# A change to a kernel

A Trainium2 kernel in raw Bass. Each change is traced through the code before it is run; then its result is given, and at the end why.

## The inputs

From the reference program:

~~~python
D_MODEL = 2048
BATCH = 1
SEQ = 256
DEPTH = 2
PLE_DIM = 256
BLOCK_Q = 128
NORM_EPS = 1e-6
N_BRANCH = 3
BRANCH_W = D_MODEL // 2
SSM_GROUP = 16
SSM_STATE = 64
SSM_GROUPS = BRANCH_W // SSM_GROUP
DT_MIN = 1e-3
DT_MAX = 1e-1
MLA_NOPE = 128
MLA_ROPE = 64
MLA_V = 128
MLA_HEADS = BRANCH_W // MLA_V
MLA_Q_RANK = D_MODEL // 4
MLA_KV_RANK = D_MODEL // 4
ROPE_THETA = 10000.0
SB_HEAD_DIM = 128
SB_HEADS = BRANCH_W // SB_HEAD_DIM
N_SSM_IN = BRANCH_W
N_SB_IN = 3 * BRANCH_W
N_GATE_PATH = N_BRANCH * BRANCH_W
N_MERGE = N_BRANCH * D_MODEL
SPLIT_SIZES = (N_SSM_IN, MLA_Q_RANK, MLA_KV_RANK, MLA_ROPE, N_SB_IN, N_GATE_PATH, N_MERGE)
N_IN = N_SSM_IN + MLA_Q_RANK + MLA_KV_RANK + MLA_ROPE + N_SB_IN + N_GATE_PATH + N_MERGE
kernel_name = "hybrid_s5_mla_stickbreaking_gated_merge"
~~~

The reference program's inputs, by name, type and shape:

~~~text
x: float32 [1, 256, 2048]
p: float32 [2, 1, 256, 256]
ln_g: float32 [2, 2048]
w_in: float32 [2, 2048, 14400]
ssm_lam_re: float32 [2, 64, 64]
ssm_lam_im: float32 [2, 64, 64]
ssm_log_dt: float32 [2, 64]
ssm_b_re: float32 [2, 64, 64, 16]
ssm_b_im: float32 [2, 64, 64, 16]
ssm_c_re: float32 [2, 64, 16, 64]
ssm_c_im: float32 [2, 64, 16, 64]
ssm_d: float32 [2, 1024]
ssm_w_glu: float32 [2, 1024, 1024]
mla_g_q: float32 [2, 512]
mla_g_kv: float32 [2, 512]
mla_w_uq: float32 [2, 512, 1536]
mla_w_ukv: float32 [2, 512, 2048]
w_branch: float32 [2, 3, 1024, 2048]
w_out: float32 [2, 2048, 2048]
ple_g: float32 [2, 2048]
w_ple_gate: float32 [2, 2048, 2048]
w_ple_proj: float32 [2, 256, 2048]
final_g: float32 [2048]
~~~

## The kernel

This version passes the check below. Parts that the changes do not touch are left out, as marked.

~~~python
import numpy as np
import concourse.bass as bass
from concourse import mybir
from contextlib import ExitStack
SEQ, D, DEPTH, W = 256, 2048, 2, 1024
P, TOK = 128, SEQ // 128
KT = D // P
PLE, LAT, ROPE, HEADS, HD = 256, 512, 64, 8, 128
GROUP, STATE = 16, 64
NTILE = W // GROUP * STATE // P
QUADS = NTILE // 4
LEVELS = 8
# ... lines 13 to 17 left out
NB = 512
HB = 3 * HD
RING = 4
# ... lines 21 to 48 left out
def build(nc, x, p, ln_g, w_in, lam_re, lam_im, log_dt, b_re, b_im, c_re, c_im, d_skip, w_glu, g_q, g_kv, w_uq,
# ... lines 50 to 54 left out
    with ctx:
        def sb(name, shape, dt=f32):
            return ctx.enter_context(nc.sbuf_tensor(name, shape, dt))
        def sem(name):
            return ctx.enter_context(nc.semaphore(name))
        x_keep = nc.dram_tensor("x_keep", [SEQ, D], f32, kind="Internal").ap()
        raw = sb("raw", [P, RING, SLOT])
        w_hi = sb("w_hi", [P, RING, SLOT], f32r)
        w_lo = sb("w_lo", [P, RING, SLOT], f32r)
        hT_hi = sb("hT_hi", [P, KT, SEQ], f32r)
        hT_lo = sb("hT_lo", [P, KT, SEQ], f32r)
        yT_hi = sb("yT_hi", [P, 8, SEQ], f32r)
        yT_lo = sb("yT_lo", [P, 8, SEQ], f32r)
        ys = sb("ys", [P, TOK, 3, W])
        ys_flat = ys[:, :, :, :].rearrange("p t b w -> p (t b w)")
        xn = ys_flat[:, 0:TOK * D].rearrange("p (t d) -> p t d", t=TOK)
        junk = ys_flat[:, TOK * D:TOK * D + D]
        gate_ssm = sb("gate_ssm", [P, TOK, W])
        p_in = gate_ssm[:, :, 0:PLE]
        fin_g = gate_ssm[:, :, :].rearrange("p t w -> p (t w)")
# ... lines 75 to 80 stand in the diff
        mla_q = reg2[:, 0:3072].rearrange("p (t c) -> p t c", t=TOK)
        mla_kv = reg2[:, 3072:7168].rearrange("p (t c) -> p t c", t=TOK)
        kr = reg2[:, 7168:7296].rearrange("p (t c) -> p t c", t=TOK)
        rope_a = reg2[:, 7296:7552]
        rope_b = reg2[:, 7552:7808]
        rope_c = reg2[:, 7808:8064]
        gates = reg2[:, 0:6144].rearrange("p (t b w) -> p t b w", t=TOK, b=3)
        tab = reg2[:, 0:2048].rearrange("p (c n) -> p c n", c=2)
        tab4 = reg2[:, 0:2048].rearrange("p (c j t) -> p c j t", c=2, j=4)
        st = reg2[:, 2048:4096].rearrange("p (c n) -> p c n", c=2)
        pr1 = reg2[:, 4096:6144].rearrange("p (c n) -> p c n", c=2)
        pr2 = reg2[:, 6144:8192].rearrange("p (c n) -> p c n", c=2)
# ... lines 93 to 133 left out
        st_p = sb("st_p", [P, TOK, D // NB])
        st_r = sb("st_r", [P, 4])
        mx = sb("mx", [P, 2])
        nmx = sb("nmx", [P, 2])
# ... lines 138 to 143 stand in the diff
        raw_loaded = [sem(f"raw_loaded{i}") for i in range(RING)]
# ... lines 145 to 152 stand in the diff
        sq_done, ms_ready, root_ready, xn_ready = sem("sq_done"), sem("ms_ready"), sem("root_ready"), sem("xn_ready")
        dt_wide_ready, s5_cols_in, s5_lam_ready, s5_exp_ready = (sem(n) for n in (
            "dt_wide_ready", "s5_cols_in", "s5_lam_ready", "s5_exp_ready"))
        s5_ang_ready, s5_trig_ready, s5_prm_ready = sem("s5_ang_ready"), sem("s5_trig_ready"), sem("s5_prm_ready")
        lat_norm, kr_ready, kr_t, kr_out, mla_in = (sem(n) for n in (
            "lat_norm", "kr_ready", "kr_t", "kr_out", "mla_in"))
        h_static, h_qkT_in, h_qkT, h_scores, h_max, h_probs, h_pT_in, h_pT, h_o_in, h_o_out = (sem(n) for n in (
            "h_static", "h_qkT_in", "h_qkT", "h_scores", "h_max", "h_probs", "h_pT_in", "h_pT", "h_o_in", "h_o_out"))
        sb_soft, sb_arg = sem("sb_soft"), sem("sb_arg")
        silu_done, lat_sq, x_block = sem("silu_done"), sem("lat_sq"), sem("x_block")
        ys_ready = sem("ys_ready")
        q_ld, q_static, q_bb, q_T_in, q_T_out, q_bu, q_bu_used, q_h, q_y, q_y_out = (sem(n) for n in (
            "q_ld", "q_static", "q_bb", "q_T_in", "q_T_out", "q_bu", "q_bu_used", "q_h", "q_y", "q_y_out"))
        sig_ready, sig_used = sem("sig_ready"), sem("sig_used")
        gelu_ready, glu_sig, merged_ready = sem("gelu_ready"), sem("glu_sig"), sem("merged_ready")
        ple_sig = sem("ple_sig")
        layer_done, out_ready = sem("layer_done"), sem("out_ready")
        pe_mark, dve_mark = sem("pe_mark"), sem("dve_mark")
# ... lines 171 to 181 left out
            def clear(self):
                self.eng.sem_clear(self.s)
                self.n = 0
# ... lines 185 to 192 stand in the diff
                    sp.dma_start(g_rows[l * NG + at:l * NG + at + n, :],
                                 src[l, :].rearrange("(k p) -> k p", p=P)).then_inc(gains_in, 16)
            sp.dma_start(masks[:, :, :], masks_in).then_inc(consts_in, 16)
            sp.dma_start(rope_t[:, :, :, :], rope_in).then_inc(consts_in, 16)
            def slab(l, seg, j, it, per, dst, src):
                sp.wait_ge(lo_ready, l * SLABS + it * per + (SLAB0[seg] + j + 1))
                slot = (SLAB0[seg] + j) % RING
                sp.dma_start(dst(raw[:, slot, :]), src).then_inc(raw_loaded[slot], 16)
            def full(r):
# ... lines 202 to 204 left out
            def cols(w, l, k0, nk, c0, nc_):
                return w[ds(l, 1), k0 * P:(k0 + nk) * P, ds(c0, nc_)].rearrange("o (k p) n -> p (o k) n", p=P)
            with sp.Fori(0, DEPTH) as l:
                if True:
                    for c, lm in enumerate((lam_re, lam_im)):
                        sp.dma_start(lam_rows[:, c, :], lm[ds(l, 1), :, :].rearrange("o (j g) s -> (o j) (g s)", g=2))\
                          .then_inc(s5_rows_in, 16)
                    sp.dma_start(dt_rows[:, :], log_dt[ds(l, 1), :].rearrange("o (j g) -> (o j) g", g=2))\
                      .then_inc(s5_rows_in, 16)
# ... lines 214 to 220 stand in the diff
                for b in range(7):
                    w, c0 = (w_uq, b * NB) if b < 3 else (w_ukv, (b - 3) * NB)
                    for j in range(2):
                        slab(l, "lat", 2 + 2 * b + j, 0, 0, full, cols(w, l, 2 * j, 2, c0, NB))
                for seg, col in (("sb", COL_SB), ("gate", COL_GATE)):
                    with sp.Fori(0, HEADS // 2) as it:
                        for j in range(KT):
                            src = w_in[ds(l, 1), j * P:(j + 1) * P, col:col + 3 * W]
                            src = src.rearrange("o p (c n) -> (o p) c n", c=3)
                            slab(l, seg, j, it, 16, head_dst, src[:, :, ds(it * 2 * HD, 2 * HD)])
                def merge(br):
                    seg = f"merge{br}"
                    with sp.Fori(0 if br else 1, 4) as n:
                        for j in range(8):
                            if br and j == RING:
                                q = n + 4 * (2 - br)
                                sp.wait_ge(ys_ready, l * 4 + 2)
                                sp.wait_ge(q_T_out, l * QUADS + q + 1)
                                for c, bm in enumerate((b_re, b_im)):
                                    sp.dma_start(b_ld[:, c, :, :],
# ... lines 241 to 247 left out
                                sp.dma_start(d_q, d_skip[ds(l, 1), ds(q * P, P)].broadcast_to([P, P])).then_inc(q_ld, 16)
                            slab(l, seg, j + (0 if br else -12), n, 12, full,
                                 cols(w_in, l, 2 * j, 2, COL_MERGE + br * D + n * NB, NB))
                        for j in range(4):
                            src = w_branch[ds(l, 1), br, 2 * j * P:(2 * j + 2) * P, ds(n * NB, NB)]
# ... lines 253 to 260 left out
                for j in range(4):
                    src = w_branch[ds(l, 1), 0, 2 * j * P:(2 * j + 2) * P, 0:NB]
                    slab(l, "branch0", j, 0, 0, full, src.rearrange("o (k p) n -> p (o k) n", p=P))
                merge(0)
                sp.wait_ge(q_y_out, l * QUADS + QUADS)
                sp.wait_ge(x_kept, l * 16 + 16)
                sp.dma_start(xs, x_keep.rearrange("(t p) d -> p t d", p=P)).then_inc(x_back, 16)
# ... lines 268 to 271 left out
                sp.wait_ge(ys_ready, l * 4 + 4)
                sp.dma_start(p_in, p[ds(l, 1), 0, :, :].rearrange("o (t p) c -> p (o t) c", p=P)).then_inc(p_loaded, 16)
# ... lines 274 to 280 left out
            sp.wait_ge(tr_in, DEPTH * NSTEP)
            sp.dma_start(fin_g, final_g.rearrange("(o n) -> o n", o=1).broadcast_to([P, D])).then_inc(fin_g_in, 16)
            for t in range(TOK):
                sp.wait_ge(out_ready, t + 1)
                sp.dma_start(out[0, t * P:(t + 1) * P, :], xn[:, t, :]).then_inc(out_done, 16)
            sp.wait_ge(out_done, 16 * TOK)
        @block.gpsimd
        def _(pool):
            pool.sem_inc(lo_ready, RING)
            with pool.Fori(0, DEPTH) as l:
                def lows(g0, groups, n):
                    with pool.Fori(0, groups) as g:
                        for slot in range(RING):
                            i = l * SLABS + g * RING + (g0 * RING + slot)
                            pool.wait_ge(slab_used, i + 1)
# ... lines 296 to 304 left out
        def _(pe):
            pe.sem_inc(slab_used, RING)
            pe.sem_inc(block_out[0], 1)
            pe.sem_inc(block_out[1], 1)
            pe.sem_inc(tr_lo, 2)
            pe.sem_inc(h_o_out, 1)
            pe.wait_ge(consts_in, 48)
            pe.wait_ge(gains_in, 16 * 4 * DEPTH)
            nc.tensor.transpose(aux[:, 0, 0:DEPTH * NG], g_rows[:, :], ident[0:DEPTH * NG, 0:DEPTH * NG])\
              .then_inc(gains_t, 1)
            def products(l, seg, j, it, per, pair, ks, n, first, last, big=True):
                slot = (SLAB0[seg] + j) % RING
                hi, lo = (hT_hi, hT_lo) if big else (yT_hi, yT_lo)
                pe.wait_ge(lo_ready, l * SLABS + it * per + (SLAB0[seg] + j + 1 + RING))
                for i, k in enumerate(ks):
                    wh, wl = (w[:, slot, i * n:(i + 1) * n] for w in (w_hi, w_lo))
                    for t in range(TOK):
                        o = main[:, 2 * pair + t, 0:n]
                        a, b = (z[:, k, t * P:(t + 1) * P] for z in (hi, lo))
                        f, e = first and i == 0, last and i == len(ks) - 1
                        nc.tensor.matmul(o, a, wh, start=f, stop=False)
                        nc.tensor.matmul(o, a, wl, start=False, stop=False)
                        m = nc.tensor.matmul(o, b, wh, start=False, stop=e)
# ... lines 328 to 340 stand in the diff
                for b in range(2):
                    if j == 0:
                        pair_free(l, seg, it, b)
                    wh, wl = (w[:, slot, 0:2 * HB].rearrange("p (c n) -> p c n", c=3)[:, :, b * HD:(b + 1) * HD]
                              for w in (w_hi, w_lo))
                    for t in range(TOK):
                        o = main[:, 2 * b + t, 0:HB].rearrange("p (c n) -> p c n", c=3)
                        x_hi, x_lo = (z[:, j, t * P:(t + 1) * P] for z in (hT_hi, hT_lo))
                        nc.tensor.matmul(o, x_hi, wh, start=j == 0, stop=False)
                        nc.tensor.matmul(o, x_hi, wl, start=False, stop=False)
                        m = nc.tensor.matmul(o, x_lo, wh, start=False, stop=j == KT - 1)
                m.then_inc(slab_used, 1)
# ... lines 353 to 358 stand in the diff
                            m = nc.tensor.transpose(trb[:, n % 2, (2 * k + t) * P:(2 * k + t + 1) * P],
                                                    src(t)[:, (per * i + k) * P:(per * i + k + 1) * P], ident[:, :])
                    m.then_inc(tr_in, 1)
# ... lines 362 to 369 stand in the diff
                for c in range(2):
                    nc.tensor.transpose(aux[:, 0, c * NTILE:(c + 1) * NTILE], lam_rows[:, c, :],
# ... lines 372 to 392 stand in the diff
                    m = nc.tensor.transpose(aux[0:ROPE, 0, t * P:(t + 1) * P], kr[:, t, :], ident[:, :])
                m.then_inc(kr_t, 1)
                def head_transposes(n, rope):
# ... lines 396 to 427 left out
                for seg in ("sb", "gate"):
# ... lines 429 to 433 left out
                    with pe.Fori(0, HEADS // 2) as it:
                        for b in range(2):
# ... lines 436 to 445 left out
                                head_out(n, lambda t: mla_kv[:, t, ds(it * 4 * HD + (2 * b + 1) * HD, HD)])
                            else:
                                head_out(n, lambda t: ys[:, t, 2, ds(it * 2 * HD + b * HD, HD)])
# ... lines 449 to 454 stand in the diff
                        if j >= 8:
# ... lines 456 to 462 stand in the diff
                            for c in range(2):
                                nc.tensor.transpose(aux[:, 0, (2 + c) * P:(3 + c) * P],
                                                    bb[:, c, :, :].rearrange("p j h -> p (j h)"), ident[:, :])
# ... lines 466 to 473 stand in the diff
                                pe.wait_ge(q_bu_used, q * 2 + 1)
                            for c in range(2):
                                for i in range(2):
# ... lines 477 to 483 stand in the diff
                        pe.wait_ge(q_h, q + 1)
                        for t in range(TOK):
# ... lines 486 to 491 left out
                for br in (2, 1):
                    merge_step(br, 0, True)
                    with pe.Fori(1, 4) as n:
                        merge_step(br, n, False)
# ... lines 496 to 502 stand in the diff
                    pe.wait_ge(block_out[1 - b], l * PAIRS + (PAIR0["logit0"] + b + 1))
                    for j in range(4):
                        transposed(l, "glu", j + 1)
                        products(l, "glu", 4 * b + j, 0, 0, 1 - b, (2 * j, 2 * j + 1), NB, j == 0, j == 3, False)
                pe.wait_ge(block_out[1], l * PAIRS + (PAIR0["logit0"] + 2))
                for i in range(2):
                    pe.wait_ge(ys_ready, l * 4 + (3 + i))
                    transposes(l, "ys0", lambda t: ys[:, t, 0, :], 2, at=2 * i)
                for j in range(4):
                    transposed(l, "ys0", j + 1)
                    products(l, "branch0", j, 0, 0, 1, (2 * j, 2 * j + 1), NB, j == 0, j == 3, False)
# ... lines 514 to 534 stand in the diff
        def _(act):
            A = nc.scalar.activation
            chain = Chain(act, act_chain)
            def split(l, seg, j, it=0, per=0):
                at = SLAB0[seg] + j
                slot = at % RING
                n = 2 * HB if SLAB0["sb"] <= at < SLAB0["merge2"] and not (seg == "gate" and j >= per) else SLOT
                i = l * SLABS + it * per + at
                act.wait_ge(raw_loaded[slot], (l * (SLABS // RING) + it * (per // RING) + (at // RING + 1)) * 16)
                act.wait_ge(slab_used, i + 1)
                A(w_hi[:, slot, 0:n], raw[:, slot, 0:n], ACT.Copy).then_inc(hi_ready, 1)
            def splits(l, seg, a, b, it=0, per=0):
                for j in range(a, b):
                    split(l, seg, j, it, per)
            def squares(b):
                for t in range(TOK):
                    m = A(junk[:, t * NB:(t + 1) * NB], xs[:, t, ds(b * NB, NB)], ACT.Square,
                          accum_out=st_p[:, t, ds(b, 1)])
                m.then_inc(sq_done, 1)
            def root(value, at):
                act.wait_ge(ms_ready, value)
                A(st_r[:, at:at + 2], st_ss[:, at:at + 2], ACT.Sqrt).then_inc(root_ready, 1)
            def highs(l, seg, steps, dst, per=2, gain=None, k0=0):
                for i in range(steps):
                    n = STEP0[seg] + i
                    act.wait_ge(tr_in, l * NSTEP + (n + 1))
                    for k in range(per):
                        kk = k0 + per * i + k
# ... lines 563 to 570 stand in the diff
                splits(l, "proj", 0, RING)
                act.wait_ge(layer_done, l + 1)
                act.dma_start(x_keep.rearrange("(t p) d -> p t d", p=P), xs).then_inc(x_kept, 16)
                root(l * 4 + 1, 0)
                highs(l, "ln", 8, hT_hi, gain=0)
                splits(l, "proj", RING, 8)
                act.wait_ge(s5_lam_ready, l * 2 + 1)
                A(sm[:, 0, :], lam[:, 2, :], ACT.Exp).then_inc(s5_exp_ready, 1)
                splits(l, "proj", 8, 12)
                act.wait_ge(s5_lam_ready, l * 2 + 2)
                A(prm[:, 0, :], sm[:, 1, :], ACT.Exp).then_inc(s5_exp_ready, 1)
# ... lines 582 to 599 stand in the diff
                with act.Fori(0, HEADS // 2) as it:
                    for b in range(2):
                        n = l * 2 * HEADS + it * 2 + b
                        splits(l, "sb", 8 * b + 4, 8 * b + 5, it, 16)
                        act.wait_ge(h_qkT_in, n + 1)
                        A(qkT[:, 0:256], trb[:, 0, 0:256], ACT.Copy, scale=MLA_SCALE)
                        A(qkT[:, 256:512], trb[:, 0, 256:512], ACT.Copy)
                        A(qrT, trb[0:ROPE, 1, 0:256], ACT.Copy, scale=MLA_SCALE).then_inc(h_qkT, 1)
                        splits(l, "sb", 8 * b + 5, 8 * b + 8, it, 16)
                        act.wait_ge(h_max, l * HEADS + it * 2 + (b + 1))
                        A(s_b[:, 0:P], s_a[:, 0:P], ACT.Exp, bias=nmx[:, 0:1], accum_out=sums[:, 0:1])
                        A(s_b[:, P:384], s_a[:, P:384], ACT.Exp, bias=nmx[:, 1:2], accum_out=sums[:, 1:2])\
                            .then_inc(h_probs, 1)
                        splits(l, "sb", 8 * b + 8, 8 * b + 10, it, 16)
                        act.wait_ge(h_pT_in, n + 1)
                        A(pT, aux[:, 1, 0:384], ACT.Copy).then_inc(h_pT, 1)
                        splits(l, "sb", 8 * b + 10, 8 * b + 11, it, 16)
                        if b == 1:
                            act.wait_ge(slab_used, used(l, "sb", 15, it, 16))
                            A(sb_qk[:, :, ds(it * 2, 1), :].rearrange("p t o c -> p t (o c)"), main[:, 0:2, 0:256],
                              ACT.Copy)
                            A(ys[:, :, 2, ds(it * 256, HD)], main[:, 0:2, 256:384], ACT.Copy)\
                                .then_inc(block_out[0], 1)
                        splits(l, "sb", 8 * b + 11, 8 * b + 12, it, 16)
                with act.Fori(0, HEADS // 2) as it:
                    for b in range(2):
# ... lines 626 to 631 left out
                        A(qkT[:, 256:512], trb[:, 0, 256:512], ACT.Copy).then_inc(h_qkT, 1)
# ... lines 633 to 636 left out
                        A(s_a, s_b, ACT.Ln, bias=one[:, 0:1]).then_inc(sb_soft, 1)
                        splits(l, "gate", 8 * b + 7, 8 * b + 9, it, 16)
                        act.wait_ge(sb_arg, g + 1)
                        A(s_b, s_c, ACT.Exp).then_inc(h_probs, 1)
                        splits(l, "gate", 8 * b + 9, 8 * b + 11, it, 16)
                        act.wait_ge(h_pT_in, n + 1)
                        A(pT, aux[:, 1, 0:384], ACT.Copy).then_inc(h_pT, 1)
                        if b == 1:
                            act.wait_ge(slab_used, used(l, "gate", 15, it, 16))
                            A(gates[:, :, :, ds(it * 256, HD)],
                              main[:, 0:2, 0:HB].rearrange("p t (c n) -> p t c n", c=3), ACT.Copy)\
                                .then_inc(block_out[0], 1)
                        splits(l, "gate", 8 * b + 11, 8 * b + 12, it, 16)
                chain.clear()
                for b in range(2):
                    act.wait_ge(block_out[b], l * PAIRS + (PAIR0["gate"] + 5))
                A(gates[:, :, 2, :], gates[:, :, 2, :], ACT.Silu).then_inc(silu_done, 1)
                A(gates[:, :, 1, :], gates[:, :, 1, :], ACT.Silu).then_inc(silu_done, 1)
                A(gate_ssm[:, :, :], gates[:, :, 0, :], ACT.Silu).then_inc(silu_done, 1)
                def sigmoid(done, pair, dst, ready):
                    act.wait_ge(slab_used, done)
                    A(dst, main[:, 2 * pair:2 * pair + 2, :], ACT.Sigmoid).then_inc(ready, 1)
# ... lines 659 to 665 stand in the diff
                        for c in range(2):
                            for i in range(4):
                                A(bbT[:, c, i, :], aux[:, 0, (2 + c) * P:(3 + c) * P], ACT.Copy,
                                  scale=rowsel[:, i:i + 1])
                        for c in range(2):
                            for g in range(2):
                                s = slice(g * STATE, (g + 1) * STATE)
                                src = aux[s, 1, c * P:(c + 1) * P].rearrange("p (j g h) -> p j g h", j=4, g=2)
                                m = A(cbd[s, c, :, g * GROUP:(g + 1) * GROUP], src[:, :, g, :], ACT.Copy,
# ... lines 675 to 683 stand in the diff
                    sigmoid(used(l, seg, 7 + j0, n, 12), 0, sig, sig_ready)
                    act.wait_ge(sig_ready, l * 12 + n + (4 * (2 - br) + 1))
                    act.sem_inc(block_out[0], 1)
                    splits(l, seg, 12 + j0, 16 + j0, n, 12)
                for br in (2, 1):
                    merge_step(br, 0, True)
                    with act.Fori(1, 4) as n:
# ... lines 691 to 699 stand in the diff
                act.sem_inc(block_out[0], 1)
                for b in range(2):
                    splits(l, "glu", 4 * b + 4, 4 * b + 8)
                    act.wait_ge(glu_sig, (l * 2 + b) * 2 + 1)
                    sigmoid(used(l, "glu", 4 * b + 3), 1 - b, sig2, glu_sig)
                highs(l, "ys0", 4, yT_hi)
                splits(l, "branch0", 4, 8)
                with act.Fori(1, 4) as n:
                    merge_step(0, n, False, j0=-12)
                highs(l, "merged", 8, hT_hi)
                with act.Fori(0, 2) as it:
                    for b in range(2):
                        splits(l, "out", 8 * b + 4, 8 * b + 12, it, 16)
                        act.wait_ge(x_block, l * 8 + it * 2 + (b + 1))
# ... lines 714 to 726 stand in the diff
            root(DEPTH * 4 + 1, 0)
        @block.vector
        def _(dve):
            v = nc.vector
            chain = Chain(dve, dve_chain)
            dve.sem_inc(sq_done, 1)
            dve.sem_inc(sig_used, 1)
            dve.sem_inc(glu_sig, 1)
# ... lines 735 to 741 stand in the diff
            for i in range(4):
                chain(v.reduce_sum(rowsel[:, i:i + 1], ident[:, 32 * i:32 * i + 32], AX.X))
            dve.wait_ge(gains_t, 1)
# ... lines 745 to 747 left out
            def lows(l, seg, steps, hi, lo, per=2, gain=None, k0=0, at=0):
                for i in range(at, at + steps):
                    n = STEP0[seg] + i
                    dve.wait_ge(tr_hi, l * NSTEP + (n + 1))
                    for k in range(per):
                        kk = k0 + per * i + k
                        s = 1.0 if gain is None else gc[:, gain + per * i + k:gain + per * i + k + 1]
# ... lines 755 to 758 left out
            def mean_square(value, at, n):
                v.tensor_scalar(st_ss[:, at:at + 2], st_ss[:, at:at + 2], 1.0 / n, EPS, ALU.mult, ALU.add)\
                    .then_inc(ms_ready, 1)
                dve.wait_ge(root_ready, value)
                chain(v.reciprocal(st_r[:, at:at + 2], st_r[:, at:at + 2]))
            def norm(value, blocks):
# ... lines 765 to 773 stand in the diff
                tt = v.tensor_tensor
                dve.wait_ge(s5_cols_in, l + 1)
                chain(v.tensor_copy(lam[:, :, :].rearrange("p c j -> p (c j)"), aux[:, 0, 0:3 * NTILE]))
# ... lines 777 to 813 left out
            def rotary(x1, x2, t, heads):
                half = ROPE // 2
# ... lines 816 to 826 left out
            def quad(l, n, br, between):
# ... lines 828 to 869 left out
                for half in range(2):
                    s = slice(half * 512, half * 512 + 512)
                    cos, sin = (tab[:, z:z + 1, s].broadcast_to([P, 2, 512]) for z in range(2))
                    dve.wait_ge(q_bu, g * 2 + (half + 1))
# ... lines 874 to 900 left out
            def merged_block(l, br, n, done):
                dve.wait_ge(sig_ready, l * 12 + n + (4 * (2 - br) + 1))
                dve.wait_ge(slab_used, done)
                dst = merged[:, :, ds(n * NB, NB)]
                if br == 2:
                    chain(v.tensor_tensor(dst, sig, main[:, 2:4, :], ALU.mult))
                    dve.sem_inc(block_out[1], 1)
                else:
                    chain(v.tensor_tensor(sig, sig, main[:, 2:4, :], ALU.mult))
                    dve.sem_inc(block_out[1], 1)
# ... lines 911 to 914 left out
            def merge_step(l, br, n, first, j0=0):
                seg = f"merge{br}"
                if br:
                    quad(l, n, br, (lambda: lows(l, f"ys{br}", 4, yT_hi, yT_lo)) if first else None)
                merged_block(l, br, n, used(l, seg, 11 + j0, n, 12))
# ... lines 920 to 929 stand in the diff
                dve.sem_inc(dt_wide_ready, 1)
# ... lines 931 to 940 stand in the diff
                    for t in range(TOK):
                        chain(v.tensor_scalar(lat[:, t, b * LAT:(b + 1) * LAT], main[:, 2 * b + t, :],
                                              st_r[:, 2 * (1 - b) + t:2 * (1 - b) + t + 1], None, ALU.mult))
                    dve.sem_inc(block_out[b], 1)
# ... lines 945 to 950 stand in the diff
                    chain(v.tensor_copy(kr[:, t, :], main[:, t, 0:ROPE]))
                dve.sem_inc(block_out[0], 1)
                for t in range(TOK):
# ... lines 954 to 956 left out
                for b in range(1, 8):
                    dst, c = (mla_q, b - 1) if b < 4 else (mla_kv, b - 4)
                    dve.wait_ge(slab_used, used(l, "lat", 2 * b + 1))
                    chain(v.tensor_copy(dst[:, :, c * NB:(c + 1) * NB], main[:, 2 * (b % 2):2 * (b % 2) + 2, :]))
                    dve.sem_inc(block_out[b % 2], 1)
# ... lines 962 to 968 left out
                with dve.Fori(0, HEADS // 2) as it:
                    for b in range(2):
# ... lines 971 to 983 left out
                        if b == 1:
                            dve.wait_ge(slab_used, used(l, "sb", 15, it, 16))
                            v.tensor_copy(sb_qk[:, :, ds(it * 2 + 1, 1), :].rearrange("p t o c -> p t (o c)"),
                                          main[:, 2:4, 0:256])
                            v.tensor_copy(ys[:, :, 2, ds(it * 256 + HD, HD)], main[:, 2:4, 256:384])\
                                .then_inc(block_out[1], 1)
# ... lines 990 to 995 left out
                with dve.Fori(0, HEADS // 2) as it:
                    for b in range(2):
# ... lines 998 to 1012 left out
                        if b == 1:
                            dve.wait_ge(slab_used, used(l, "gate", 15, it, 16))
                            v.tensor_copy(gates[:, :, :, ds(it * 256 + HD, HD)],
                                          main[:, 2:4, 0:HB].rearrange("p t (c n) -> p t c n", c=3))\
                                .then_inc(block_out[1], 1)
# ... lines 1018 to 1033 left out
                for b in range(2):
                    dve.wait_ge(glu_sig, (l * 2 + b) * 2 + 2)
                    dve.sem_inc(block_out[1 - b], 1)
                    s = slice(b * NB, (b + 1) * NB)
                    chain(v.tensor_tensor(sig2, sig2, gate_ssm[:, :, s], ALU.mult))
                    chain(v.tensor_tensor(ys[:, :, 0, s], ys[:, :, 0, s], sig2, ALU.mult))
# ... lines 1040 to 1042 left out
                merged_block(l, 0, 0, used(l, "branch0", 3))
                chain.clear()
                with dve.Fori(1, 4) as n:
                    merge_step(l, 0, n, False, j0=-12)
                lows(l, "merged", 8, hT_hi, hT_lo)
                dve.wait_ge(x_back, l * 16 + 16)
                for b in range(4):
                    dve.wait_ge(slab_used, used(l, "out", 8 * b + 7))
                    s = slice(b * NB, (b + 1) * NB)
                    pair = slice(2 * (b % 2), 2 * (b % 2) + 2)
                    chain(v.tensor_tensor(xs[:, :, s], xs[:, :, s], main[:, pair, :], ALU.add))
# ... lines 1054 to 1064 stand in the diff
                    dve.wait_ge(ple_sig, (l * 4 + b) * 2 + 2)
                    dve.sem_inc(block_out[b % 2], 1)
                    chain(v.tensor_tensor(reg1[:, :, s], reg1[:, :, s], sig, ALU.mult))
                    dve.sem_inc(ple_sig, 1)
                    chain(v.tensor_tensor(xs[:, :, s], xs[:, :, s], reg1[:, :, s], ALU.add))
# ... lines 1070 to 1074 left out
            mean_square(DEPTH * 4 + 1, 0, D)
            dve.wait_ge(fin_g_in, 16)
            for t in range(TOK):
                v.scalar_tensor_tensor(out=xn[:, t, :], in0=xs[:, t, :], scalar=st_r[:, t:t + 1], in1=fin_g,
# ... lines 1079 to 1111 left out
~~~

## The check

Each version is built for the chip and then run in the instruction-level simulator with its race detector on. The run must end, and the outputs must be finite and agree with the reference within bounds. A version can fail by a data race, a semaphore race, a deadlock, NaN or inf, wrong values, a read of memory that it has not written, or a refusal by the build. The simulator fills memory that was never written with NaN and refuses most reads of bytes that still belong to an earlier tile. The race detector takes semaphore waits and drains, with what follows from them, as order. Queue order serves between TensorE's matmuls and transposes, except in the row-tile case below; on another engine it does not order a compute instruction's write after an earlier compute instruction's read, whatever the distance. It also counts as data races, when nothing orders them, two engines on one PSUM bank and 32-partition quadrant, reads included; two matmuls from different row tiles of one tiling mode into one bank and quadrant; and two Pool instructions in which different Q7 cores both read or both write the same 16 partitions, the cores being counted from each operand's start partition. A wait on an engine's compute instruction covers its earlier compute instructions. Most reads of SBUF or PSUM bytes last written under another tensor's name are refused, padding included.

## Change 1, to the kernel above

~~~diff
--- before.py
+++ after.py
@@ -75,6 +75,7 @@
         reg1 = sb("reg1", [P, TOK, D])
         reg2 = sb("reg2", [P, 8192])
         lat = reg1[:, :, 0:2 * LAT]
+        e_ple = reg1
         sb_qk = reg1[:, :, :].rearrange("p t (h c) -> p t h c", h=HEADS)
         merged = reg1
         xs = reg2[:, 0:TOK * D].rearrange("p (t d) -> p t d", t=TOK)
@@ -138,6 +139,8 @@
         sums = sb("sums", [P, 2])
         rsum = sb("rsum", [P, 2])
         one = sb("one", [P, 1])
+        warm = sb("warm", [P, 1])
+        one_ready = sem("one_ready")
         main = ctx.enter_context(nc.psum_tensor("main", [P, 4, NB], f32))
         trb = ctx.enter_context(nc.psum_tensor("trb", [P, 2, NB], f32))
         aux = ctx.enter_context(nc.psum_tensor("aux", [P, 2, NB], f32))
@@ -145,8 +148,9 @@
         hi_ready, lo_ready, slab_used = sem("hi_ready"), sem("lo_ready"), sem("slab_used")
         block_out = [sem("pair_a_out"), sem("pair_b_out")]
         tr_in, tr_hi, tr_lo = sem("tr_in"), sem("tr_hi"), sem("tr_lo")
-        consts_in, gains_in, x_in, x_kept, x_back, s5_rows_in = (sem(n) for n in (
-            "consts_in", "gains_in", "x_in", "x_kept", "x_back", "s5_rows_in"))
+        consts_in, gains_in, x_kept, x_back, s5_rows_in = (sem(n) for n in (
+            "consts_in", "gains_in", "x_kept", "x_back", "s5_rows_in"))
+        x_in = [sem(f"x_in{b}") for b in range(D // NB)]
         p_loaded, fin_g_in, out_done = sem("p_loaded"), sem("fin_g_in"), sem("out_done")
         act_chain, dve_chain = sem("act_chain"), sem("dve_chain")
         gains_t, gains_ready = sem("gains_t"), sem("gains_ready")
@@ -185,8 +189,9 @@
         block = ctx.enter_context(nc.Block())
         @block.sync
         def _(sp):
-            sp.dma_start(reg2[:, 0:TOK * D].rearrange("p (t d) -> p t d", t=TOK),
-                         x.rearrange("b (t p) d -> p (b t) d", p=P)).then_inc(x_in, 16)
+            for b in range(D // NB):
+                c = slice(b * NB, (b + 1) * NB)
+                sp.dma_start(xs[:, :, c], x[0, :, c].rearrange("(t p) d -> p t d", p=P)).then_inc(x_in[b], 16)
             sp.dma_start(ident[:, :], ident_in).then_inc(consts_in, 16)
             for l in range(DEPTH):
                 for src, at, n in ((ln_g, 0, 16), (ple_g, 16, 16), (g_q, 32, 4), (g_kv, 36, 4)):
@@ -214,7 +219,7 @@
                 with sp.Fori(0, 2) as it:
                     for b in range(2):
                         for j in range(8):
-                            slab(l, "proj", 8 * b + j, it, 16, full, cols(w_in, l, 2 * j, 2, it * 1024 + b * NB, NB))
+                            slab(l, "proj", 8 * b + j, it, 16, full, cols(w_in, l, 2 * j, 2, it * -W + W + b * NB, NB))
                 for j in range(2):
                     slab(l, "lat", j, 0, 0, lambda r: r[:, 0:8 * ROPE].rearrange("p (k n) -> p k n", k=8),
                          cols(w_in, l, 8 * j, 8, COL_KR, ROPE))
@@ -328,13 +333,21 @@
                 m.then_inc(slab_used, 1)
             def pair_free(l, seg, it, b):
                 pe.wait_ge(block_out[b % 2], l * PAIRS + it + (PAIR0[seg] + b // 2 + 1))
-            def whole_block(l, seg, b, it, per, nslab, n=NB, big=True, k0=0, after=None):
-                pair_free(l, seg, it, b)
+            def whole_block(l, seg, b, nslab, n=NB, big=True, k0=0, before=None):
+                pair_free(l, seg, 0, b)
                 for j in range(nslab):
-                    if after:
-                        transposed(l, after, j + 1)
-                    products(l, seg, nslab * b + j, it, per, b % 2, (k0 + 2 * j, k0 + 2 * j + 1), n, j == 0,
+                    if before:
+                        before(j)
+                    products(l, seg, nslab * b + j, 0, 0, b % 2, (k0 + 2 * j, k0 + 2 * j + 1), n, j == 0,
                              j == nslab - 1, big)
+            def four_blocks(l, seg, operand, src, extra=None):
+                def feed(j):
+                    if j < 3:
+                        transposes(l, operand, src, 2, at=2 * j + 2)
+                    transposed(l, operand, j + 1)
+                transposes(l, operand, src, 2)
+                for b in range(4):
+                    whole_block(l, seg, b, 8, before=feed if b == 0 else extra if b == 2 else None)
             def two_heads_products(l, seg, j, it):
                 slot = (SLAB0[seg] + j) % RING
                 pe.wait_ge(lo_ready, l * SLABS + it * 16 + (SLAB0[seg] + j + 1 + RING))
@@ -353,6 +366,8 @@
             def transposes(l, seg, src, steps, per=2, at=0):
                 for i in range(at, at + steps):
                     n = STEP0[seg] + i
+                    if seg in ("ln", "ple") and i == 4:
+                        pe.wait_ge(xn_ready, l * 4 + (2 if seg == "ln" else 4))
                     pe.wait_ge(tr_lo, l * NSTEP + (n + 1))
                     for k in range(per):
                         for t in range(TOK):
@@ -362,8 +377,7 @@
             def transposed(l, seg, steps):
                 pe.wait_ge(tr_lo, l * NSTEP + (STEP0[seg] + steps + 2))
             with pe.Fori(0, DEPTH) as l:
-                pe.wait_ge(xn_ready, l * 2 + 1)
-                transposes(l, "ln", lambda t: xn[:, t, :], 8)
+                pe.wait_ge(xn_ready, l * 4 + 1)
                 pe.wait_ge(gains_ready, 1)
                 pe.wait_ge(dt_wide_ready, l + 1)
                 pe.sem_inc(pe_mark, 1)
@@ -372,21 +386,20 @@
                                         ident[0:NTILE, 0:NTILE])
                 nc.tensor.transpose(aux[:, 0, 2 * NTILE:3 * NTILE], dt_wide[:, :, :].rearrange("j g s -> j (g s)"),
                                     ident[0:NTILE, 0:NTILE]).then_inc(s5_cols_in, 1)
-                with pe.Fori(0, 2) as it:
-                    for b in range(2):
-                        whole_block(l, "proj", b, it, 16, 8, after=None if b else "ln")
+                def latents(j):
+                    if j in (3, 5):
+                        seg = "qlat" if j == 3 else "kvlat"
+                        pe.wait_ge(lat_norm, l * 2 + j // 2)
+                        transposes(l, seg, lambda t: lat[:, t, (j // 5) * LAT:(j // 5 + 1) * LAT], 2)
+                four_blocks(l, "proj", "ln", lambda t: xn[:, t, :], extra=latents)
                 pair_free(l, "lat", 0, 0)
                 for j in range(2):
                     products(l, "lat", j, 0, 0, 0, range(8 * j, 8 * j + 8), ROPE, j == 0, j == 1)
-                pe.wait_ge(lat_norm, l * 2 + 1)
-                transposes(l, "qlat", lambda t: lat[:, t, 0:LAT], 2)
-                pe.wait_ge(lat_norm, l * 2 + 2)
-                transposes(l, "kvlat", lambda t: lat[:, t, LAT:2 * LAT], 2)
                 transposed(l, "qlat", 2)
                 for b in range(1, 8):
                     if b == 4:
                         transposed(l, "kvlat", 2)
-                    whole_block(l, "lat", b, 0, 0, 2, big=False, k0=0 if b < 4 else 4)
+                    whole_block(l, "lat", b, 2, big=False, k0=0 if b < 4 else 4)
                 pe.wait_ge(kr_ready, l + 1)
                 pe.sem_inc(pe_mark, 1)
                 for t in range(TOK):
@@ -449,6 +462,8 @@
                 def merge_step(br, n, first, j0=0):
                     seg = f"merge{br}"
                     q = l * QUADS + n + 4 * (2 - br)
+                    late = first and br == 2
+                    at_T, at_bu, at_ys = (5, (7, 9), 6) if late else (1, (3, 6), 5)
                     for j in range(12):
                         if j in (0, 8):
                             pair_free(l, seg, n, j // 8 + j0 // 6)
@@ -456,7 +471,7 @@
                             transposed(l, f"ys{br}", j - 7)
                         ks = (2 * j, 2 * j + 1) if j < 8 else (2 * j - 16, 2 * j - 15)
                         products(l, seg, j + j0, n, 12, j // 8, ks, NB, j in (0, 8), j in (7, 11), j < 8)
-                        if br and j == 1:
+                        if br and j == at_T:
                             pe.wait_ge(q_bb, q + 1)
                             for t in range(TOK):
                                 nc.tensor.transpose(aux[:, 0, t * P:(t + 1) * P], u_q[:, t, :], ident[:, :])
@@ -466,8 +481,8 @@
                             for c in range(2):
                                 m = nc.tensor.transpose(aux[:, 1, c * P:(c + 1) * P], c_ld[:, c, :], ident[:, :])
                             m.then_inc(q_T_in, 1)
-                        if br and j in (3, 6):
-                            half = j // 6
+                        if br and j in at_bu:
+                            half = at_bu.index(j)
                             if half == 0:
                                 pe.wait_ge(q_T_out, q + 2)
                             else:
@@ -477,7 +492,7 @@
                                     m = nc.tensor.matmul(aux[:, c, i * SEQ:(i + 1) * SEQ],
                                                          bbT[:, c, 2 * half + i, :], uT, start=True, stop=True)
                             m.then_inc(q_bu, 1)
-                        if first and j == 5:
+                        if first and j == at_ys:
                             pe.wait_ge(ys_ready, l * 4 + (3 - br))
                             transposes(l, f"ys{br}", lambda t: ys[:, t, br, :], 4)
                     if br:
@@ -496,7 +511,7 @@
                 pair_free(l, "logit0", 0, 0)
                 for j in range(8):
                     products(l, "logit0", j, 0, 0, 0, (2 * j, 2 * j + 1), NB, j == 0, j == 7)
-                    if j == 5:
+                    if j == 7:
                         pe.wait_ge(gelu_ready, l + 1)
                         transposes(l, "glu", lambda t: ys[:, t, 0, :], 4)
                 for b in range(2):
@@ -514,21 +529,15 @@
                 with pe.Fori(1, 4) as n:
                     merge_step(0, n, False, j0=-12)
                 pe.wait_ge(merged_ready, l * 4 + 4)
-                transposes(l, "merged", lambda t: merged[:, t, :], 8)
-                with pe.Fori(0, 2) as it:
-                    for b in range(2):
-                        whole_block(l, "out", b, it, 16, 8, after=None if b else "merged")
+                four_blocks(l, "out", "merged", lambda t: merged[:, t, :])
                 pe.wait_ge(p_loaded, l * 16 + 16)
                 transposes(l, "p", lambda t: p_in[:, t, :], 2, per=1)
                 transposed(l, "p", 2)
                 for b in range(4):
                     pair_free(l, "pproj", 0, b)
                     products(l, "pproj", b, 0, 0, b % 2, (0, 1), NB, True, True, False)
-                pe.wait_ge(xn_ready, l * 2 + 2)
-                transposes(l, "ple", lambda t: xn[:, t, :], 8)
-                with pe.Fori(0, 2) as it:
-                    for b in range(2):
-                        whole_block(l, "ple", b, it, 16, 8, after=None if b else "ple")
+                pe.wait_ge(xn_ready, l * 4 + 3)
+                four_blocks(l, "ple", "ple", lambda t: xn[:, t, :])
         def used(l, seg, j, it=0, per=0):
             return l * SLABS + it * per + (SLAB0[seg] + j + 1 + RING)
         @block.scalar
@@ -563,8 +572,10 @@
                         s = 1.0 if gain is None else gc[:, gain + per * i + k:gain + per * i + k + 1]
                         m = A(dst[:, kk, :], trb[:, n % 2, 2 * k * P:(2 * k + 2) * P], ACT.Copy, scale=s)
                     m.then_inc(tr_hi, 1)
-            act.wait_ge(x_in, 16)
+            act.wait_ge(one_ready, 1)
+            A(warm[:, :], one[:, :], ACT.Sqrt)
             for b in range(D // NB):
+                act.wait_ge(x_in[b], 16)
                 act.wait_ge(sq_done, b + 1)
                 squares(b)
             with act.Fori(0, DEPTH) as l:
@@ -582,18 +593,19 @@
                 act.wait_ge(s5_ang_ready, l + 1)
                 A(pw[:, 0, 1, :], sm[:, 2, :], ACT.Sin)
                 A(pw[:, 0, 0, :], sm[:, 3, :], ACT.Sin).then_inc(s5_trig_ready, 1)
-                splits(l, "proj", 12, 24 + RING)
+                splits(l, "proj", 12, 13)
                 for b in range(2):
-                    act.wait_ge(slab_used, used(l, "proj", 16 + 8 * b + 7))
+                    act.wait_ge(slab_used, used(l, "proj", 8 * b + 7))
                     for t in range(TOK):
                         m = A(junk[:, t * NB:(t + 1) * NB], main[:, 2 * b + t, :], ACT.Square,
                               accum_out=st_ss[:, 2 * (1 - b) + t:2 * (1 - b) + t + 1])
                     m.then_inc(lat_sq, 1)
                     root(l * 4 + 2 + b, 2 * (1 - b))
-                    if b == 0:
-                        splits(l, "proj", 24 + RING, 32 + RING)
+                    splits(l, "proj", 13 + 7 * b, 20 + 4 * b)
                 highs(l, "qlat", 2, yT_hi, gain=32)
+                splits(l, "proj", 24, 26)
                 highs(l, "kvlat", 2, yT_hi, gain=36, k0=4)
+                splits(l, "proj", 26, 32 + RING)
                 splits(l, "lat", RING, 16 + RING)
                 act.wait_ge(kr_t, l + 1)
                 A(krT, aux[0:ROPE, 0, 0:SEQ], ACT.Copy).then_inc(kr_out, 1)
@@ -659,7 +671,9 @@
                 def merge_step(br, n, first, j0=0):
                     seg = f"merge{br}"
                     q = l * QUADS + n + 4 * (2 - br)
-                    splits(l, seg, 4 + j0, 6 + j0, n, 12)
+                    late = first and br == 2
+                    at_T = 10 if late else 6
+                    splits(l, seg, 4 + j0, at_T + j0, n, 12)
                     if br:
                         act.wait_ge(q_T_in, q + 1)
                         A(uT, aux[:, 0, 0:SEQ], ACT.Copy)
@@ -675,9 +689,9 @@
                                       scale=-1.0 if c else 1.0)
                         m.then_inc(q_T_out, 1)
                     if first:
-                        splits(l, seg, 6 + j0, 10 + j0, n, 12)
+                        splits(l, seg, at_T + j0, (11 if late else 10) + j0, n, 12)
                         highs(l, f"ys{br}", 4, yT_hi)
-                        splits(l, seg, 10 + j0, 12 + j0, n, 12)
+                        splits(l, seg, (11 if late else 10) + j0, 12 + j0, n, 12)
                     else:
                         splits(l, seg, 6 + j0, 12 + j0, n, 12)
                     act.wait_ge(sig_used, l * 12 + n + (4 * (2 - br) + 1))
@@ -691,9 +705,8 @@
                         merge_step(br, n, False)
                 act.wait_ge(q_y_out, l * QUADS + QUADS)
                 A(ys[:, :, 0, :], ys[:, :, 0, :], ACT.Gelu_apprx_tanh).then_inc(gelu_ready, 1)
-                splits(l, "logit0", 4, 10)
+                splits(l, "logit0", 4, 12)
                 highs(l, "glu", 4, yT_hi)
-                splits(l, "logit0", 10, 12)
                 act.wait_ge(sig_used, l * 12 + 9)
                 sigmoid(used(l, "logit0", 7), 0, sig, sig_ready)
                 act.wait_ge(sig_ready, l * 12 + 9)
@@ -714,13 +727,19 @@
                         act.wait_ge(sq_done, l * 8 + it * 2 + (b + 5))
                         squares(it * 2 + b)
                 highs(l, "p", 2, yT_hi, per=1)
-                splits(l, "pproj", 4, 8)
                 root(l * 4 + 4, 0)
+                for b in range(4):
+                    act.wait_ge(slab_used, used(l, "pproj", b))
+                    A(e_ple[:, :, b * NB:(b + 1) * NB], main[:, 2 * (b % 2):2 * (b % 2) + 2, :], ACT.Copy)\
+                        .then_inc(block_out[b % 2], 1)
+                    split(l, "pproj", 4 + b)
                 highs(l, "ple", 8, hT_hi, gain=16)
                 for b in range(4):
                     splits(l, "ple", 8 * b + 4, min(8 * b + 12, 32))
                     act.wait_ge(ple_sig, (l * 4 + b) * 2 + 1)
                     sigmoid(used(l, "ple", 8 * b + 7), b % 2, sig, ple_sig)
+                    if b == 3:
+                        A(warm[:, :], one[:, :], ACT.Sqrt)
                     act.wait_ge(x_block, l * 8 + (b + 5))
                     act.wait_ge(sq_done, l * 8 + (b + 9))
                     squares(b)
@@ -735,7 +754,7 @@
             dve.sem_inc(ple_sig, 1)
             dve.sem_inc(layer_done, 1)
             dve.sem_inc(q_T_out, 1)
-            chain(v.memset(one[:, :], 1.0))
+            v.memset(one[:, :], 1.0).then_inc(one_ready, 1)
             chain(v.memset(bb, 0.0))
             chain(v.memset(cbd, 0.0))
             dve.wait_ge(consts_in, 48)
@@ -765,9 +784,11 @@
                 dve.wait_ge(sq_done, blocks + 1)
                 chain(v.reduce_sum(st_ss[:, 0:2], st_p[:, :, :], AX.X))
                 mean_square(value, 0, D)
-                for t in range(TOK):
-                    m = v.tensor_scalar(xn[:, t, :], xs[:, t, :], st_r[:, t:t + 1], None, ALU.mult)
-                return m
+                for half in range(2):
+                    c = slice(half * D // 2, (half + 1) * D // 2)
+                    for t in range(TOK):
+                        m = v.tensor_scalar(xn[:, t, c], xs[:, t, c], st_r[:, t:t + 1], None, ALU.mult)
+                    m.then_inc(xn_ready, 1)
             def s5_parameters(l):
                 lre, lim, ldt = (lam[:, i, :] for i in range(3))
                 dt, ar, ang, quarter, k, r, ni, den = (sm[:, i, :] for i in range(8))
@@ -920,10 +941,9 @@
                 if br:
                     quad_out(l, n, br)
                 chain.clear()
-            dve.wait_ge(x_in, 16)
             with dve.Fori(0, DEPTH) as l:
                 chain(v.tensor_copy(gc[:, :], g_all[:, ds(l * NG, NG)]))
-                norm(l * 4 + 1, l * 8 + 4).then_inc(xn_ready, 1)
+                norm(l * 4 + 1, l * 8 + 4)
                 dve.wait_ge(s5_rows_in, l * 48 + 48)
                 chain(v.tensor_copy(dt_wide[:, :, :], dt_rows[:, :].rearrange("j (g o) -> j g o", o=1)
                                     .broadcast_to([NTILE, 2, STATE])))
@@ -931,10 +951,6 @@
                 lows(l, "ln", 8, hT_hi, hT_lo, gain=0)
                 s5_parameters(l)
                 chain.clear()
-                for b in range(2):
-                    dve.wait_ge(slab_used, used(l, "proj", 8 * b + 7))
-                    v.tensor_copy(ys[:, :, 0, b * NB:(b + 1) * NB], main[:, 2 * b:2 * b + 2, :])\
-                        .then_inc(block_out[b], 1)
                 for b in range(2):
                     dve.wait_ge(lat_sq, l * 2 + (b + 1))
                     mean_square(l * 4 + 2 + b, 2 * (1 - b), LAT)
@@ -945,6 +961,10 @@
                     dve.sem_inc(lat_norm, 1)
                 lows(l, "qlat", 2, yT_hi, yT_lo, gain=32)
                 lows(l, "kvlat", 2, yT_hi, yT_lo, gain=36, k0=4)
+                for b in range(2):
+                    dve.wait_ge(slab_used, used(l, "proj", 16 + 8 * b + 7))
+                    v.tensor_copy(ys[:, :, 0, b * NB:(b + 1) * NB], main[:, 2 * b:2 * b + 2, :])\
+                        .then_inc(block_out[b], 1)
                 dve.wait_ge(x_kept, l * 16 + 16)
                 dve.wait_ge(slab_used, used(l, "lat", 1))
                 for t in range(TOK):
@@ -1054,11 +1074,7 @@
                     dve.sem_inc(block_out[b % 2], 1)
                     dve.sem_inc(x_block, 1)
                 lows(l, "p", 2, yT_hi, yT_lo, per=1)
-                for b in range(4):
-                    dve.wait_ge(slab_used, used(l, "pproj", b))
-                    v.tensor_copy(reg1[:, :, b * NB:(b + 1) * NB], main[:, 2 * (b % 2):2 * (b % 2) + 2, :])\
-                        .then_inc(block_out[b % 2], 1)
-                norm(l * 4 + 4, l * 8 + 8).then_inc(xn_ready, 1)
+                norm(l * 4 + 4, l * 8 + 8)
                 lows(l, "ple", 8, hT_hi, hT_lo, gain=16)
                 for b in range(4):
                     s = slice(b * NB, (b + 1) * NB)
~~~

### Trace

1. Hunks in order.
- `e_ple = reg1`: an alias. `warm` [P,1] and `one_ready` are new. `x_in` becomes four semaphores.
- SP loads `xs` in four column pieces. The proj column becomes `it * -W + W + b*NB`.
- PE: `whole_block` loses `it` and `per`. `four_blocks` interleaves transposes (trb, tr_in, tr_lo) with slabs. `transposes` waits on `xn_ready` at i == 4.
- PE: `latents` runs inside proj block 2. merge_step gets `at_T`, `at_bu`, `at_ys`. glu transposes move to j == 7.
- ACT: warm Sqrt, x_in per block, new split ranges 13/20/24/26, pproj copies into `e_ple` with `block_out`.
- DVE: `one` memset signals, `norm` writes halves, the x_in wait is removed, ssm copies move after lows kvlat, pproj copies are removed.

2. Input load. `squares(b)` follows `act.wait_ge(x_in[b], 16)`, one semaphore per DMA, so no count mixes two transfers. DVE loses `dve.wait_ge(x_in, 16)`. Does it read xs early? norm waits `sq_done >= blocks + 1` = 5 in layer 0: the initial 1 plus four squares, each behind its own x_in. The ACT store to x_keep also follows all four waits. Ordered.

3. `one` and `warm`. ACT waits `one_ready >= 1`, incremented by the memset itself. Later `warm` writes at b == 3 sit behind many waits on PE and DVE work that itself follows later ACT increments. `warm` is never read. [P,1] SBUF operands are ordinary ones for ScalarE.

4. Columns. it=0 gives 1024 and 1536 (q and kv latents); it=1 gives 0 and 512 (ssm). PE uses slabs 8b+j, 0 to 31, the same numbers as SP's it*16+8b+j. pair_free(…,0,b) wants PAIR0+b//2+1: blocks 0,1 → +1 and 2,3 → +2, as before.

5. xn halves. Half 0 is columns 0:1024, and steps 0 to 3 read 8 tiles of 128 = 1024. `xn_ready` rises twice per norm, four per layer. PE waits 4l+1, 4l+2 (ln step 4), 4l+3, 4l+4 (ple step 4). These agree. Each increment hangs on the t=1 instruction, and a wait on it covers t=0.

6. four_blocks on ln. First steps 0,1. feed(0): steps 2,3, then tr_lo for step 0, then slab 0. feed(1): 4,5, slab 1. feed(2): 6,7, slab 2. feed(3): nothing new. Can ACT block this? ACT splits slabs 0..3 first, then runs all eight highs, then split 4. PE needs only slabs 0..2 before step 7, so no cycle. Step n waits for lows of n-2, so the trb bank is free. Highs of step i write hT tiles 2i,2i+1 while slab j<i reads 2j,2j+1: disjoint. Older hT readers precede tr_in on PE, whose matmuls complete in order. Merged and ple run alike; slabs 0..3 of "out" and "ple" were split by the preceding ranges.

7. The s5 transposes now precede ln transposes. `dt_wide_ready` comes from DVE after norm and before its lows, so there is no cycle. Gains in aux are protected by `gains_ready`.

8. Latents and splits. Split i needs slab i-4 used.
- ACT up to split 12 needs slab 8, block 1, which needs nothing from the latent copies. Then slab 7 used, squares of main banks 0,1, lat_sq, root.
- Splits 13..19 need slab 15 at most. Then squares of banks 2,3 and root. Splits 20..23 need slabs 16..19.
- Slab 16 needs block_out[0] from DVE's b=0 latent copy. Slab 19 (j=3) waits lat_norm 2l+1, from that copy, then issues qlat transposes. Both tr_lo waits are met by ln lows.
- highs qlat, then splits 24,25 need slabs 20,21. Slab 21 (j=5) waits lat_norm 2l+2; its kvlat transposes wait for qlat lows, whose highs ACT has already run.
- highs kvlat, splits 26..35 need slab 31 at most. Block 3 needs block_out[1] from DVE b=1.
No cycle appears.

9. Removed DVE wait on slab_used for proj 7 and 15: latent reads of main are reached through lat_sq, which ACT signals after slab_used. The ssm copies wait slabs 23 and 31 and write ys branch 0, flat 0:1024 and 3072:4096. PE read xn there long before. junk starts at 4096, so it does not overlap.

10. st_ss and st_r. Latent b=1 overwrites columns 0:2, last used by norm. ACT has by then passed ms_ready for b=0, a later DVE instruction, so DVE's reads of st_r are over.

11. pproj on ACT. Does it race with merged? The copy waits used("pproj", b), after PE's transposes of merged. DVE reads reg1 after `ple_sig` from a later ACT sigmoid. block_out: ACT's increment for b=0 follows PE's product, which followed pair_free on DVE's out increment, so different increments cannot meet one wait. Split 4+b needs pproj slab b, the very one just waited for. `root(l*4+4)` stands first, and DVE reaches it with lows p and sq_done only. Banks: PE fills the other pair while ACT copies.

12. glu. ACT splits logit0 to 11 (slab 7 used), then highs. PE transposes after slab 7. Formerly these transposes stood before slabs 6 and 7, so DVE's lows cannot have depended on the logit0 sigmoid. Consistent.

13. merge_step, br 2, first. PE: slab 5, T transposes, slab 6, ys2 transposes, slab 7, bu half 0, slab 8, slab 9, bu half 1. ACT: splits 4..9 (slab 5), T copies and q_T_out, split 10 (slab 6), highs, split 11 (slab 7). These match. SP's loads at j == 4 need only the previous q_T_out and ys_ready 2. For other steps at_bu (3,6) gives halves 0,1 as j//6 did.

14. The suspicion here is DVE. ys transposes of steps 2,3 need `between` (the lows), now ahead of q_bu half 0. If `between` stood after `dve.wait_ge(q_bu, g * 2 + (half + 1))` for half 0, PE and DVE would block each other. Its call is in left-out lines. The earlier order (bu0, ys, bu1) allows a call before the loop or between the halves. No printed line shows a fault, and ACT's matching order (T, then highs) fits a call before the loop.

15. Weighing. Every count and handoff in print closes. The riskiest new access is the ACT write of `e_ple`, closed by `act.wait_ge(slab_used, used(l, "pproj", b))`; the riskiest order is step 14, with deadlock as the alternative. The forecast is a pass.

Verdict before the run: it passes the check (chance of passing: 77 in 100).

### Result

The version passed the check.

## Why change 1 passed

A near version deadlocked:

~~~text
DeadlockException: Deadlock detected!
simulate(): machine quiescent with 34 timeline(s) still parked — deadlock:
  core 0 I-1650: parked on SemWait { wait: SyncWait { sync_type: semaphore, id: 105, ant_name: Some("hi_ready"), wait_mode: sem_ge_reg, wait_value: None, wait_reg: Some("Pool_tmp_1646") }, receive_overhead_ns: 35 }
  core 0 I-1893: parked on SemWait { wait: SyncWait { sync_type: semaphore, id: 106, ant_name: Some("lo_ready"), wait_mode: sem_ge_reg, wait_value: None, wait_reg: Some("PE_tmp_1890") }, receive_overhead_ns: 29 }
  core 0 I-6260: parked on SemWait { wait: SyncWait { sync_type: semaphore, id: 110, ant_name: Some("tr_in")
~~~

From that version to this one:

~~~diff
--- before.py
+++ after.py
@@ -343,6 +343,6 @@
             def four_blocks(l, seg, operand, src, extra=None):
                 def feed(j):
-                    if j < KT // 2 - 2:
-                        transposes(l, operand, src, 1, at=j + 2)
+                    if j < 3:
+                        transposes(l, operand, src, 2, at=2 * j + 2)
                     transposed(l, operand, j + 1)
                 transposes(l, operand, src, 2)
~~~

The riskiest place is the interleaving in `four_blocks`. For "ln", ACT runs `splits(l, "proj", 0, RING)`, then `highs(l, "ln", 8, hT_hi, gain=0)`, and only then `splits(l, "proj", RING, 8)`. So slab 4 is not split until all eight transpose steps have arrived. PE must therefore issue step 7 before it waits for slab 4.

Here `if j < 3:` with `transposes(l, operand, src, 2, at=2 * j + 2)` issues steps 2,3, then 4,5, then 6,7. Step 7 goes out in `feed(2)`, after the products of slabs 0 and 1 only, and both of those were split before the highs.

The near version issued one step per slab while `j < KT // 2 - 2`, that is j < 6. Step 6 came before slab 4, and step 7 only in `feed(5)`, after slab 4's products. PE then waits on `lo_ready` for slab 4, Pool on `hi_ready` for it, and ACT on `tr_in` for step 7. The message shows these three waits. It names Pool and PE through their registers; that the `tr_in` waiter is ACT, and that the "ln" call is the one that stuck, is likely. The deciding rule is a cycle of waits across in-order instruction streams, read from the code and matched by the message. The chip was not run.

The trace in hindsight. The forecast was right. Step 6 decided it: it set PE's interleaved steps against "ACT splits slabs 0..3 first, then runs all eight highs, then split 4", which is the cycle that the near version fell into.

Step 6 has one false count: "PE needs only slabs 0..2 before step 7". `feed(2)` runs before the products of slab 2, so only slabs 0 and 1 come first. The conclusion stands.

Step 14 rested on the left-out lines of `quad` for where `between` is called. The pass settles for the simulator that this call does not block the late `br` 2 step. It also settles the latent interleaving of step 8 there.

To carry over. When one engine's transposes are spread among its products, find how many steps the engine that evacuates them consumes before it prepares the next slab, and check that the last step is issued before the first product that needs that slab.
